# A change to a kernel

A Trainium2 kernel in Tile for eight cores. Each change is traced through the code before it is run; then its result is given, and at the end why.

## The inputs

From the reference program:

~~~python
D_MODEL = 1024
BATCH = 1
SEQ = 512
DEPTH = 1
HEAD_DIM = 64
NSA_HEADS = D_MODEL // (2 * HEAD_DIM)
NSA_KV_GROUPS = max(1, NSA_HEADS // 4)
NSA_HPG = NSA_HEADS // NSA_KV_GROUPS
NSA_CMP_LEN = 32
NSA_CMP_STRIDE = 16
NSA_CMP_HID = 128
NSA_SEL_BLOCK = 64
NSA_SEL_TOP = 16
NSA_WINDOW = 512
NSA_Q_CHUNK = 64
MOBA_HEADS = D_MODEL // (2 * HEAD_DIM)
MOBA_BLOCK = 256
MOBA_TOP = 3
MOBA_Q_CHUNK = 32
N_EXPERTS = 32
TOP_K = 4
D_FF = 1024
SWIGLU_LIMIT = 7.0
SWIGLU_ALPHA = 1.702
MOE_BLOCK = 128
EPS = 1e-6
NEG = -1e30
FORCE_SCORE = 1e4
NSA_W = NSA_HEADS * HEAD_DIM
NSA_KV_W = NSA_KV_GROUPS * HEAD_DIM
MOBA_W = MOBA_HEADS * HEAD_DIM
MIX_W = NSA_W + MOBA_W
IN_WIDTHS = (NSA_W, NSA_KV_W, NSA_KV_W, NSA_KV_W, NSA_KV_W, NSA_KV_W, NSA_KV_W,
             3 * NSA_HEADS, MOBA_W, MOBA_W, MOBA_W)
IN_W = sum(IN_WIDTHS)
kernel_name = 'hybrid_nsa_moba_moe_block'
_gather_blocks = jax.vmap(jax.vmap(lambda blocks, idx: blocks[idx]))
_drawn_inputs = setup_float32
def setup_float32(seed: int = 0) -> dict:
    key = jax.random.key(0)
    ks = jax.random.split(key, 21)
    n = jax.random.normal
    f32 = jnp.float32
    D = D_MODEL
    return {
        'x': n(ks[0], (BATCH, SEQ, D), f32),
        'c': n(ks[1], (BATCH, D), f32),
        'ada_w': n(ks[2], (DEPTH, D, 6 * D), f32) * (0.5 * D ** -0.5),
        'ada_b': n(ks[3], (DEPTH, 6 * D), f32) * 0.01,
        'ln1_g': 1.0 + 0.01 * n(ks[4], (DEPTH, D), f32),
        'ln2_g': 1.0 + 0.01 * n(ks[5], (DEPTH, D), f32),
        'w_in': n(ks[6], (DEPTH, D, IN_W), f32) * D ** -0.5,
        'nsa_q_gain': 1.0 + 0.01 * n(ks[7], (DEPTH, HEAD_DIM), f32),
        'nsa_k_gain': 1.0 + 0.01 * n(ks[8], (DEPTH, HEAD_DIM), f32),
        'nsa_cmp_pos': 0.1 * n(ks[9], (DEPTH, 2, NSA_CMP_LEN, HEAD_DIM), f32),
        'nsa_cmp_w1': n(ks[10], (DEPTH, 2, NSA_CMP_LEN * HEAD_DIM, NSA_CMP_HID), f32) * (NSA_CMP_LEN * HEAD_DIM) ** -0.5,
        'nsa_cmp_w2': n(ks[11], (DEPTH, 2, NSA_CMP_HID, HEAD_DIM), f32) * NSA_CMP_HID ** -0.5,
        'moba_q_gain': 1.0 + 0.01 * n(ks[12], (DEPTH, HEAD_DIM), f32),
        'moba_k_gain': 1.0 + 0.01 * n(ks[13], (DEPTH, HEAD_DIM), f32),
        'w_out': n(ks[14], (DEPTH, MIX_W, D), f32) * MIX_W ** -0.5,
        'router_w': n(ks[15], (DEPTH, D, N_EXPERTS), f32) * D ** -0.5,
        'router_b': 0.01 * n(ks[16], (DEPTH, N_EXPERTS), f32),
        'exp_w1': n(ks[17], (DEPTH, N_EXPERTS, D, 2 * D_FF), f32) * D ** -0.5,
        'exp_b1': 0.01 * n(ks[18], (DEPTH, N_EXPERTS, 2 * D_FF), f32),
        'exp_w2': n(ks[19], (DEPTH, N_EXPERTS, D_FF, D), f32) * D_FF ** -0.5,
        'exp_b2': 0.01 * n(ks[20], (DEPTH, N_EXPERTS, D), f32),
    }
def setup_float32(seed=0):
    import zlib
    import numpy as np
    out = dict(_drawn_inputs(seed))
    spreads = {}
    factors = {'ada_b': 3.58,
     'ln1_g': 8.0,
     'ln2_g': 4.694,
     'nsa_q_gain': 8.0,
     'nsa_k_gain': 8.0,
     'nsa_cmp_pos': 4.675,
     'moba_q_gain': 8.0,
     'moba_k_gain': 8.0,
     'router_b': 4.72,
     'exp_b1': 24.57,
     'exp_b2': 64.0}
    for name, (base, spread) in spreads.items():
        noise = np.random.default_rng([zlib.crc32(name.encode()), seed]).standard_normal(out[name].shape)
        drawn = base * np.exp(spread * noise) if base else spread * noise
        out[name] = jnp.asarray(drawn.astype(out[name].dtype))
    for name, factor in factors.items():
        out[name] = (out[name] * factor).astype(out[name].dtype)
    return out
def setup_inputs():
    return {k: jnp.asarray(v).astype(jnp.bfloat16) for k, v in setup_float32(0).items()}
~~~

## The kernel

This version passes the check below. Parts that the changes do not touch are left out, as marked.

~~~python
import numpy as np
import ml_dtypes
from contextlib import ExitStack
from concourse import bass, mybir
BF = mybir.dt.bfloat16
F32 = mybir.dt.float32
FH = mybir.dt.float16
I32 = mybir.dt.int32
ACT = mybir.ActivationFunctionType
ALU = mybir.AluOpType
AX = mybir.AxisListType
DEP = mybir.DependencyInfo(mybir.DependencyClass.Sync, mybir.DependencyReason.DATA)
GROUP = [list(range(8))]
ALL8 = ("core_a", "core_b", "hbm")
S, D, DFF, NE, EPC = 512, 1024, 1024, 32, 4
NEG = -30000.0
CAP = 128
C_ID, C_MQ, C_TRI, C_IOTA, C_CMQ, C_SEL16, C_SEL = 0, 128, 256, 384, 512, 636, 652
C_N = 908
KA = 3 * 512 + 31
WC = 579
def input_shard_spec():
    return {
        "exp_w1": (None, ALL8, None, None),
        "exp_b1": (None, ALL8, None),
        "exp_w2": (None, ALL8, None, None),
    }
# ... lines 28 to 62 left out
class Arena:
    def __init__(self, pool, start, size):
        self.pool, self.at, self.end = pool, start, start + size
    def tile(self, shape, dt, name):
        n = mybir.dt.size(dt)
        for s in shape[1:]:
            n *= s
        n = (n + 31) // 32 * 32
        assert self.at + n <= self.end, (name, self.at, n, self.end)
        t = self.pool.tile(shape, dt, name=name, offset=self.at)
        self.at += n
        return t
def kernel(tc, ins, outs):
# ... lines 76 to 83 left out
    KB = 1024
    E0 = 24 * KB
    W0 = 80 * KB
    NS = 6
    X0 = 176 * KB
    with ExitStack() as es:
        M = es.enter_context(tc.sbuf_pool(name="M", bufs=1))
        PS = es.enter_context(tc.psum_pool(name="PS", bufs=8))
        nb = [0]
        def bank(shape, dt=F32, name="bk"):
            nb[0] += 1
            return PS.tile(shape, dt, name=f"{name}{nb[0]}", tag="b")
        R0 = Arena(M, 0, E0)
        E = Arena(M, E0, W0 - E0)
        def slot_arena(i, n=1):
            return Arena(M, W0 + 16 * KB * i, 16 * KB * n)
        ident_t = R0.tile([128, 128], BF, "ident_t")
        C = R0.tile([128, C_N], BF, "C")
        ones = R0.tile([128, 128], BF, "ones")
        blk = R0.tile([128, 128], BF, "blk")
        identh = R0.tile([128, 128], FH, "identh")
        identf = R0.tile([128, 128], F32, "identf")
        epsn = {n: R0.tile([128, 1], F32, f"eps{n}") for n in (D, 64)}
        one1 = R0.tile([1, 1], FH, "one1")
        x2p = R0.tile([64, D], F32, "x2p")
        x2T = R0.tile([128, 8, 64], F32, "x2T")
        g2b = R0.tile([128, D], FH, "g2b")
        gown = R0.tile([64, NE], FH, "gown")
        GoT = R0.tile([NE, 64], FH, "GoT")
        b2s = R0.tile([NE, D], BF, "b2s")
        mod2 = R0.tile([128, 8, 4], FH, "mod2")
        h2all = R0.tile([128, 4, D], FH, "h2all")
        gall = R0.tile([128, 4, NE], FH, "gall")
        ge = R0.tile([128, 4, EPC], F32, "ge")
        mk = R0.tile([128, 4, EPC], BF, "mk")
        slot = R0.tile([128, 4, EPC], F32, "slot")
        cnti = R0.tile([1, EPC], I32, "cnti")
        ident = ident_t[:]
        EL = Arena(M, X0, 16 * KB)
        PR = EL.tile([128, 4, D], FH, "PR")
        ada1 = EL.tile([128, 8, 256], BF, "ada1")
        wo = EL.tile([128, D], BF, "wo")
        xown = EL.tile([64, D], BF, "xown")
        win = E.tile([128, 8, WC], BF, "win")
        hT = E.tile([128, 8, S], FH, "hT")
        xt = E.tile([128, 4, D], BF, "xt")
        cw1 = E.tile([128, 8, 128], BF, "cw1")
        wog = E.tile([128, D], FH, "wog")
        c8 = E.tile([8, 128], BF, "c8")
        cw2 = E.tile([128, 2, 64], BF, "cw2")
        gn = E.tile([3, 128], BF, "gn")
        lng = E.tile([16, 128], BF, "lng")
        posr = E.tile([8, 128], BF, "posr")
        adab = E.tile([1, 768], BF, "adab")
        rw = E.tile([128, 8, NE], BF, "rw")
        rb = E.tile([1, NE], BF, "rb")
        b1r = R0.tile([128, 128], BF, "b1r")
        rwf = E.tile([128, 8, NE], F32, "rwf")
        qTT = E.tile([68, 2 * S], FH, "qTT")
        kTT = E.tile([68, KA], FH, "kTT")
        V = E.tile([128, 4, 3, 64], FH, "V")
        neg1 = E.tile([128, 1], F32, "neg1")
        gates = E.tile([128, 4, 3], F32, "gates")
        pha = E.tile([128, 8, 64], FH, "pha")
        kcS = E.tile([128, S], FH, "kcS")
        cT = E.tile([128, 8], FH, "cT")
        cf = E.tile([128, 8], F32, "cf")
        ce = E.tile([128, 8], F32, "ce")
        mine1 = E.tile([128, 2], FH, "mine1")
        mine2 = E.tile([128, 4], FH, "mine2")
        mod1 = E.tile([128, 8, 2], FH, "mod1")
        ss = E.tile([128, 4], F32, "ss")
        rs = E.tile([128, 4], F32, "rs")
        lnT = E.tile([128, 16], F32, "lnT")
        gnT = E.tile([128, 3], F32, "gnT")
        posT = E.tile([128, 8], FH, "posT")
        aT = E.tile([128, 8], F32, "aT")
        bT = E.tile([128, 8], F32, "bT")
        A2T = E.tile([128, 8], F32, "A2T")
        cst = E.tile([64, NE], F32, "cst")
        sh2b = E.tile([64, D], FH, "sh2b")
        sh2T = E.tile([128, 8], F32, "sh2T")
        ea = E.at
        h, g = pid, pid // 4
        lh, dh = pid % 4 // 2, pid % 2
        lhg, dhg = pidg % 4 // 2, pidg % 2
        big = []
        def load(dst, src, depth=4, **kw):
            ins_ = nc.sync.dma_start(dst, src, **kw)
            if len(big) >= depth:
                tc.add_manual_dep(ins_.ins, big[-depth].ins.name, DEP, reason="shallow queue")
            big.append(ins_)
# ... lines 176 to 180 left out
        for k in range(0, 8, 4):
            load(ada1[:, k:k + 4, :], av[:, k:k + 4, bass.ds(pid * 256, 256)])
        nc.gpsimd.dma_start(adab[:, 0:256], ins["ada_b"][:, bass.ds(pidg * 256, 256)])
        nc.gpsimd.dma_start(adab[:, 256:768], ins["ada_b"][:, bass.ds(pidg * 512 + 2048, 512)])
        xv = ins["x"].rearrange("b (i p) d -> (b p) i d", p=128)
        for i in range(4):
# ... lines 187 to 193 left out
        def load_cw1():
            for c in range(2):
                cv_ = ins["nsa_cmp_w1"][0, c].rearrange("(h j q e d) n -> q h e d j n", h=2, j=8, q=2, e=2)
                for q in range(2):
                    r = 64 * c + 32 * q
                    load(cw1[r:r + 32, :, :], cv_[q, bass.ds(lh, 1), bass.ds(dh, 1)].rearrange("h e d j n -> (h e d) j n"))
        for n_, (dst, src, n) in enumerate(cols):
            if n_ == 4:
                load_cw1()
            load(win[:, :, dst:dst + n], wv[:, :, bass.ds(src, n)], allow_slow_non_contiguous=True)
        pieces = []
        def load_piece():
            n = len(pieces)
            e, part = divmod(n, 3)
            t = slot_arena(n % NS).tile([128, 8, 1024], BF, f"w{n}")
# ... lines 209 to 211 left out
            if n == 11:
                for j in range(4):
                    for q in range(2):
                        load(t[:, 4 * q:4 * q + 4, 256 * j:256 * j + 256], src[:, 4 * q:4 * q + 4, 256 * j:256 * j + 256])
            else:
                for q in range(8):
                    load(t[:, q, :], src[:, q, :])
            pieces.append(t)
        late = {}
        def late_loads():
            ada2 = late["ada2"] = Arena(M, E0 + 9280 + 8 * KB, 8 * KB).tile([128, 8, 512], BF, "ada2")
            for k in range(0, 8, 2):
                load(ada2[:, k:k + 2, :], av[:, k:k + 2, bass.ds(pid * 512 + 2048, 512)])
            wov = ins["w_out"].rearrange("l (s q p) c -> (l s) q p c", s=2, p=64)
            for s in range(2):
                load(wo[64 * s:64 * s + 64, :], wov[s, bass.ds(pid, 1)].rearrange("q p c -> (q p) c"))
            for _ in range(NS):
                load_piece()
        MAN = {mybir.EngineType.PE, mybir.EngineType.Activation, mybir.EngineType.DVE, mybir.EngineType.Pool}
# ... lines 231 to 241 left out
        nc.vector.memset(blk[64:128, 64:128], 1.0)
        nc.vector.memset(one1[:], 1.0)
        nc.vector.memset(b1r[:], 0.0)
        nc.vector.memset(neg1[:], -1.0)
        for r, c, nme in ((0, 0, "nsa_q_gain"), (0, 64, "moba_q_gain"), (1, 0, "nsa_k_gain"), (1, 64, "nsa_k_gain"),
                          (2, 0, "moba_k_gain"), (2, 64, "moba_k_gain")):
            nc.gpsimd.dma_start(gn[r:r + 1, c:c + 64], ins[nme][:, :])
        ea2 = ea + 2 * KB
        assert ea2 + 7 * KB <= W0, ea2
        wt = ones[:].unsqueeze(1).to_broadcast([128, 4, 128])
        pw = bank([128, S], name="pw")
        def warm(n):
            for _ in range(n):
                nc.tensor.matmul(pw[:].rearrange("p (a b) -> p a b", a=4), ones[:], wt, start=True, stop=True)
        def rsq(dst, src, n, p=128):
            nc.scalar.activation(dst, src, ACT.Ln, bias=epsn[n][0:p])
            nc.scalar.activation(dst, dst, ACT.Exp, scale=-0.5)
        warm(6)
        pt = bank([128, 8], BF)
        nc.tensor.transpose(pt[:], c8[:], ident[0:8, 0:8])
        nc.vector.tensor_copy(identh[:], ident)
        nc.vector.tensor_copy(cf[:], pt[:])
        nc.vector.tensor_scalar(ce[:], cf[:], -1.0, 80.0, ALU.mult, ALU.min)
        nc.scalar.activation(ce[:], ce[:], ACT.Exp)
        nc.vector.tensor_scalar_add(ce[:], ce[:], 1.0)
        nc.vector.reciprocal(ce[:], ce[:])
        nc.vector.tensor_mul(cT[:], cf[:], ce[:])
        def mod_part(w, off, mine, mod, n, sem):
            pm = bank([128, n])
            for c in range(n):
                for k in range(8):
                    nc.tensor.matmul(pm[:, c:c + 1], w[:, k, 128 * c:128 * c + 128], cT[:, k:k + 1], start=k == 0, stop=False)
                nc.tensor.matmul(pm[:, c:c + 1], adab[0:1, off + 128 * c:off + 128 * c + 128], one1[:], start=False, stop=True)
            nc.vector.tensor_copy(mine[:], pm[:])
            return cc.remote_dma_broadcast_einops(mod[:], mine[:], remote_sem=sem, repeat="R p c -> S p R c")
        warm(2)
        inc_mod1 = mod_part(ada1, 0, mine1, mod1, 2, s_mod1)
        warm(6)
        for c in range(2):
            pv_ = ins["nsa_cmp_pos"][0, c].rearrange("(h j q) d -> q h j d", h=2, q=2)
            for q in range(2):
                r = 64 * c + 32 * q
                nc.gpsimd.dma_start(posr[:, r:r + 32], pv_[q, bass.ds(lhg, 1), :, bass.ds(dhg * 32, 32)].rearrange("h j d -> (h j) d"))
        cc.wait_inc(s_mod1, inc_mod1, acquire=[mod1[:]])
        junk = [hT[:, 2 * b:2 * b + 2, :].rearrange("p a s -> p (a s)") for b in range(2)]
        for i in (0, 2):
            nc.scalar.activation(junk[0], xt[:, i, :], ACT.Square, accum_out=ss[:, i:i + 1])
            nc.vector.scalar_tensor_tensor(junk[1], xt[:, i + 1, :], 1.0, xt[:, i + 1, :], ALU.mult, ALU.mult, accum_out=ss[:, i + 1:i + 2])
        pt = bank([128, 16], BF)
        nc.tensor.transpose(pt[:], lng[:], ident[0:16, 0:16])
        nc.vector.tensor_copy(lnT[:], pt[:])
        m1 = mod1[:].rearrange("p r c -> p (r c)")
        nc.vector.scalar_tensor_tensor(aT[:], m1[:, 8:16], 1.0, lnT[:, 0:8], ALU.add, ALU.mult)
        nc.vector.tensor_copy(bT[:], m1[:, 0:8])
        rsq(rs[:], ss[:], D)
        warm(7)
        dx = [Arena(M, ea2 + KB * 5 + 256 * i, 256).tile([128, 128], FH, f"dx{i}") for i in range(4)]
        for i in range(4):
            nc.vector.tensor_scalar(dx[i][:], identh[:], rs[:, i:i + 1], 32.0, ALU.mult, ALU.mult)
        def ln1_chunk(k):
            ptx = bank([128, S], name="ptx")
            for i in range(4):
                nc.tensor.matmul(ptx[:, 128 * i:128 * i + 128], xt[:, i, 128 * k:128 * k + 128], dx[i][:], start=True, stop=True)
            if k % 2:
                nc.scalar.activation(hT[:, k, :], ptx[:], ACT.Identity, bias=bT[:, k:k + 1], scale=aT[:, k:k + 1])
            else:
                nc.vector.tensor_scalar(hT[:, k, :], ptx[:], aT[:, k:k + 1], bT[:, k:k + 1], ALU.mult, ALU.add)
        wD = Arena(M, ea, 2 * KB).tile([128, 8, 4, 32], BF, "wD")
# ... lines 310 to 314 left out
        nc.gpsimd.dma_start(cw2[:], ins["nsa_cmp_w2"].rearrange("l c p d -> p (l c) d"))
        def proj(lhsT, rows):
            pz = bank([rows, S], name="pz")
            for k in range(8):
                nc.tensor.matmul(pz[:], lhsT(k), hT[:, k, :], start=k == 0, stop=k == 7)
            return pz
# ... lines 321 to 323 left out
        W = 495
# ... lines 325 to 327 left out
        class Normed:
            def __init__(self, n, cols, outs_, gi):
                self.outs, self.gi, self.rows = outs_, gi, 64 * len(outs_)
                self.pz = proj(lambda k: win[:, k, cols:cols + self.rows], self.rows)
                ar = Arena(M, ea2 + 3 * KB * (n % 2), 3 * KB)
                self.sq = ar.tile([self.rows, S], BF, f"sq{n}")
                self.rr = ar.tile([self.rows, S], F32, f"rr{n}")
            def square(self):
                nc.scalar.activation(self.sq[:], self.pz[:], ACT.Square)
            def scale(self):
                rows = self.rows
                pss = bank([rows, S], name="pss")
                nc.tensor.matmul(pss[:], blk[0:rows, 0:rows], self.sq[:], start=True, stop=True)
                rsq(self.rr[:], pss[:], 64, rows)
                for b, dst in enumerate(self.outs):
                    r = slice(64 * b, 64 * b + 64)
                    nc.vector.scalar_tensor_tensor(dst[0:64, :], self.pz[r, :], gnT[r, self.gi:self.gi + 1], self.rr[r, :], ALU.mult, ALU.mult)
        pz = bank([128, S], name="pz")
        for k in range(10):
# ... lines 347 to 356 left out
        nc.vector.tensor_copy(kcS[0:32, 0:W], pz[0:32, bass.ds(lv, W)])
        nc.scalar.copy(kcS[32:64, 0:W], pz[32:64, bass.ds(la + 1, W)])
        nc.vector.tensor_copy(gnT[:], pt[:])
        nc.vector.tensor_copy(kcS[64:96, 0:W], pz[64:96, bass.ds(lv, W)])
        nc.scalar.copy(kcS[96:128, 0:W], pz[96:128, bass.ds(la + 1, W)])
        nc.vector.tensor_scalar_mul(gnT[:, 1:3], gnT[:, 1:3], 8.0)
        nc.vector.tensor_copy(posT[:], pt2[:])
# ... lines 364 to 373 left out
        CA = Arena(M, ea2 + 6 * KB, W0 - ea2 - 6 * KB)
        phs = CA.tile([128, 64], FH, "phs")
        for c in range(2):
            nc.vector.tensor_copy(phs[:, 32 * c:32 * c + 32], ph[c][:])
        inc_pha = cc.remote_dma_broadcast_einops(pha[:], phs[:], remote_sem=s_pha, repeat="R p c -> S p R c")
        nc.gpsimd.dma_start(rw[:], ins["router_w"].rearrange("l (k p) e -> (l p) k e", p=128))
        nc.gpsimd.dma_start(rb[:], ins["router_b"][:, :])
        for i in range(4):
            nc.gpsimd.dma_start(xown[16 * i:16 * i + 16, :], ins["x"][0, bass.ds(pidg * 16 + 128 * i, 16), :])
        nA.scale()
        nC.square()
        nB = Normed(2, 128, (kT[0], kT[1]), 1)
        nC.scale()
        nB.square()
        def vproj(i):
            pB = bank([128, 195], name="pB")
            for k in range(8):
                nc.tensor.matmul(pB[:], hT[:, k, 128 * i:128 * i + 128], win[:, k, 384:579], start=k == 0, stop=k == 7)
            nc.vector.tensor_copy(V[:, i, :, :].rearrange("p a d -> p (a d)"), pB[:, 0:192])
            nc.vector.tensor_scalar(gates[:, i, 0:3], pB[:, 192:195], -1.0, 80.0, ALU.mult, ALU.min)
        vproj(0)
        vproj(1)
        nB.scale()
        vproj(2)
        gf = gates[:]
        m2 = mod2[:].rearrange("p r c -> p (r c)")
        m2r = R0.tile([32, 128], FH, "m2r")
        def spread(off, j):
            pb = bank([128, 512], name="pb")
            for k in range(4):
                r = off + 4 * j + k
                nc.tensor.matmul(pb[:, 128 * k:128 * k + 128], identh[0:32, r:r + 1].to_broadcast([32, 128]), m2r[:], start=True, stop=True)
            return slice(512 * j, 512 * j + 512), pb
        AT = Arena(M, E0, 9280)
        osum = AT.tile([128, 4, 64], F32, "osum")
        ob = AT.tile([128, 4, 128], FH, "ob")
        oT = AT.tile([128, 4, 128], FH, "oT")
        st = AT.tile([128, 4, 16], F32, "st")
        PTR = [ea2 + 4 * KB, ea2 + 5 * KB, AT.at, AT.at + KB]
        Pp = Arena(M, E0 + 9280, 8 * KB).tile([128, 4, D], FH, "Pp")
        vcA = CA.tile([31, 64], FH, "vcA")
        hx = CA.tile([128, 64], F32, "hx")
        gx = CA.tile([128, 2, 31], F32, "gx")
        gu = CA.tile([128, 2, 31], F32, "gu")
        hid = CA.tile([128, 2, 31], FH, "hid")
        kcq = CA.tile([31, 64], F32, "kcq")
        kss = CA.tile([31, 1], F32, "kss")
        kcn = CA.tile([31, 64], FH, "kcn")
        att = ((qT[1], kT[2], 2), (qT[0], kT[0], 0), (qT[0], kT[1], 1))
        items = [(3, 0), (2, 0), (1, 0), (0, 0), None, (3, 1), (3, 2), (2, 1), (2, 2), (1, 1), (1, 2), (0, 1), (0, 2)]
        N = len(items)
        Ps, PTs, pos_, pss_ = {}, {}, {}, {}
        def stage_a(n):
            if items[n] is None:
                psc = pss_[n] = bank([128, 4, 31], name="psc")
                nc.tensor.matmul(psc[:].rearrange("p i n -> p (i n)"), ident, C[:, C_CMQ:C_CMQ + 124], start=True, stop=False, skip_group_check=True)
                for i in range(4):
                    nc.tensor.matmul(psc[:, i, :], qT[0][:, 128 * i:128 * i + 128], kTc, start=False, stop=i == 3, skip_group_check=True)
            else:
                i, a = items[n]
                q, k, _ = att[a]
                w = 128 * (i + 1)
                ps = pss_[n] = bank([128, w], name="ps")
                nc.tensor.matmul(ps[:], q[:, 128 * i:128 * i + 128], k[:, 0:w], start=True, stop=False, skip_group_check=True)
                nc.tensor.matmul(ps[:, w - 128:w], ident, C[:, C_MQ:C_MQ + 128], start=False, stop=True, skip_group_check=True)
        def stage_m(n):
            ar = Arena(M, ea2 + KB * (n % 4), KB)
            ps = pss_.pop(n)
            if items[n] is None:
                nc.vector.tensor_reduce(st[:, :, 3], ps[:], AX.X, ALU.max, negate=True)
                nc.vector.tensor_scalar_min(st[:, :, 3], st[:, :, 3], 20000.0)
                P = ar.tile([128, 4, 31], FH, f"P{n}")
                for i in range(4):
                    nc.scalar.activation(P[:, i, :], ps[:, i, :], ACT.Exp, bias=st[:, i, 3:4], accum_out=st[:, i, 7:8])
            else:
                i, a = items[n]
                P = ar.tile([128, 128 * (i + 1)], FH, f"P{n}")
                nc.vector.tensor_reduce(st[:, i, a:a + 1], ps[:], AX.X, ALU.max, negate=True)
                nc.scalar.activation(P[:], ps[:], ACT.Exp, bias=st[:, i, a:a + 1], accum_out=st[:, i, 4 + a:5 + a])
            Ps[n] = P
        def stage_b(n):
            P = Ps.pop(n)
            rows, w = (31, 512) if items[n] is None else (128, 128 * (items[n][0] + 1))
            PT = Arena(M, PTR[n % 4], KB).tile([rows, w], FH, f"PT{n}")
            ptp = bank([rows, w], FH, "ptp")
            for j in range(w // 128):
                src = P[:, j, :] if items[n] is None else P[:, 128 * j:128 * j + 128]
                nc.tensor.transpose(ptp[:, 128 * j:128 * j + 128], src, identh[:])
            if n % 2 == 0:
                nc.vector.tensor_copy(PT[:], ptp[:])
            else:
                nc.scalar.copy(PT[:], ptp[:])
            PTs[n] = PT
        def stage_c(n):
            PT = PTs.pop(n)
            if items[n] is None:
                pos_["c"] = poc = bank([128, 4, 64], name="poc")
                for i in range(4):
                    nc.tensor.matmul(poc[:, i, :], PT[:, 128 * i:128 * i + 128], vcA[:], start=True, stop=True)
                nc.vector.tensor_scalar_max(st[:, :, 11], st[:, :, 7], 1e-20)
                nc.vector.reciprocal(st[:, :, 11], st[:, :, 11])
                nc.vector.tensor_mul(st[:, :, 11], st[:, :, 11], gates[:, :, 0])
                nc.vector.tensor_mul(osum[:], poc[:], st[:, :, 11:12].to_broadcast([128, 4, 64]))
                return
            i, a = items[n]
            po = bank([128, 64], name="po")
            for j in range(i + 1):
                nc.tensor.matmul(po[:], PT[:, 128 * j:128 * j + 128], V[:, j, att[a][2], :], start=j == 0, stop=j == i)
            rc = st[:, i, 8 + a:9 + a]
            nc.vector.reciprocal(rc, st[:, i, 4 + a:5 + a])
            if a:
                nc.vector.tensor_mul(rc, rc, gates[:, i, a:a + 1])
            if a == 0:
                nc.scalar.mul(ob[:, i, 64:128], po[:], rc)
            else:
                dst = osum[:, i, :] if a == 1 else ob[:, i, 0:64]
                nc.vector.scalar_tensor_tensor(dst, po[:], rc, osum[:, i, :], ALU.mult, ALU.add)
        def fin_b(i):
            pto = bank([128, 128], FH, "pto")
            nc.tensor.transpose(pto[:], ob[:, i, :], identh[:])
            nc.scalar.copy(oT[:, i, :], pto[:])
        def fin_c(i):
            for j in range(2):
                sl = slice(512 * j, 512 * j + 512)
                pp = bank([128, 512], name="pp")
                nc.tensor.matmul(pp[:], oT[:, i, :], wog[:, sl], start=True, stop=True)
                if j:
                    nc.scalar.copy(Pp[:, i, sl], pp[:])
                else:
                    nc.vector.tensor_copy(Pp[:, i, sl], pp[:])
            o_sent.append(cc.remote_dma_broadcast_einops(PR[:, i, :], Pp[:, i, :], remote_sem=s_pr, rearrange="R (S t) c -> S (R t) c"))
        def cmp0():
            cc.wait_inc(s_pha, inc_pha, acquire=[pha[:]])
            nc.vector.tensor_reduce(hx[:], pha[:, bass.ds(gv, 4), :].rearrange("p r c -> p c r"), AX.X, ALU.add)
            for c in range(2):
                nc.vector.tensor_scalar(gx[:, c, :], hx[:, 32 * c:32 * c + 31], hx[:, 32 * c + 31:32 * c + 32], None, ALU.add)
            nc.vector.tensor_mul(gu[:], gx[:], gx[:])
            nc.vector.tensor_scalar(gu[:], gu[:], 0.044715, 1.0, ALU.mult, ALU.add)
            nc.vector.tensor_mul(gu[:], gu[:], gx[:])
            nc.vector.tensor_scalar(gu[:], gu[:], -2.0 * 0.7978845608028654, 80.0, ALU.mult, ALU.min)
        def cmp1():
            nc.scalar.activation(gu[:], gu[:], ACT.Exp)
            nc.vector.tensor_scalar_add(gu[:], gu[:], 1.0)
            nc.vector.reciprocal(gu[:], gu[:])
            nc.vector.tensor_mul(hid[:], gu[:], gx[:])
        def cmp2():
            pk = pos_["pk"] = bank([31, 2, 64], name="pk")
            for c in range(2):
                nc.tensor.matmul(pk[:, c, :], hid[:, c, :], cw2[:, c, :], start=True, stop=True)
            nc.scalar.activation(kcq[:], pk[:, 0, :], ACT.Square, accum_out=kss[:])
            rsq(kss[:], kss[:], 64, 31)
        def cmp3():
            pk = pos_["pk"]
            nc.vector.tensor_scalar_mul(kcn[:], pk[:, 0, :], kss[:])
            nc.vector.tensor_copy(vcA[:], pk[:, 1, :])
        def cmp4():
            pkt = bank([64, 31], FH, "pkt")
            nc.tensor.transpose(pkt[:], kcn[:], identh[0:31, 0:31])
            nc.vector.tensor_scalar_mul(kTc[0:64, :], pkt[:], gnT[0:64, 1:2])
        def mod_a():
            cc.wait_inc(s_mod2, pos_["m2"], acquire=[mod2[:]])
            pm2 = bank([32, 128], FH, "pm2")
            nc.tensor.transpose(pm2[:], m2, identh[:])
            nc.vector.tensor_copy(m2r[:], pm2[:])
            nc.gpsimd.tensor_scalar(A2T[:], m2[:, 16:24], 1.0, 32.0, ALU.add, ALU.mult)
            nc.gpsimd.tensor_mul(A2T[:], A2T[:], lnT[:, 8:16])
            nc.gpsimd.tensor_copy(sh2T[:], m2[:, 8:16])
        def mod_b(j):
            sl, pb = spread(0, j)
            nc.vector.tensor_mul(wog[:, sl], pb[:], wo[:, sl])
        def mod_c():
            nc.gpsimd.tensor_copy(rwf[:], rw[:])
            nc.gpsimd.dma_start(b1r[0:64, :], ins["exp_b1"].rearrange("l e (c p) -> (l e c) p", p=128))
            nc.gpsimd.dma_start(b2s[:], ins["exp_b2"].rearrange("l e d -> (l e) d"))
        def mod_d(j):
            sl, pb = spread(8, j)
            (nc.vector.tensor_copy, nc.scalar.copy)[j](sh2b[:, sl], pb[0:64, :])
        def mod2_send():
            pos_["m2"] = mod_part(late["ada2"], 256, mine2, mod2, 4, s_mod2)
        def gate_exp():
            nc.scalar.activation(gf, gf, ACT.Exp)
            nc.vector.tensor_scalar_add(gf, gf, 1.0)
            nc.vector.reciprocal(gf, gf)
        c_step = {items[n]: n + 4 for n in range(N)}
        extra = {0: [lambda: vproj(3), cmp0], 1: [mod2_send, cmp1, gate_exp], 2: [cmp2], 3: [cmp3, cmp4], 6: [mod_a],
                 7: [lambda: mod_b(0)], 8: [lambda: mod_b(1)], 9: [mod_c]}
        free = 0
        for i in (3, 2, 1, 0):
            s0 = max(free, c_step[(i, 2)])
            for d, f in enumerate((fin_b, fin_c)):
                extra.setdefault(s0 + d, []).append(lambda i=i, f=f: f(i))
            free = s0 + 1
        o_sent = []
        for n in range(max(max(extra), N + 4) + 1):
            if n < N:
                stage_a(n)
                warm(1)
            if 0 <= n - 3 < N:
                stage_b(n - 3)
            if 0 <= n - 4 < N:
                stage_c(n - 4)
            if 0 <= n - 1 < N:
                stage_m(n - 1)
            for f in extra.get(n, []):
                f()
        L = Arena(M, E0, 9280 + 8 * KB)
        x2a = L.tile([128, 8, 64], F32, "x2a")
        h2x = L.tile([64, D], FH, "h2x")
        sq2 = L.tile([128, 8, 64], BF, "sq2")
        x2h = L.tile([128, 8, 64], FH, "x2h")
        r2 = L.tile([64, 1], F32, "r2")
        lg = L.tile([64, NE], F32, "lg")
        m8 = L.tile([64, 8], F32, "m8")
        nm = L.tile([64, 1], F32, "nm")
        ex = L.tile([64, NE], F32, "ex")
        gs = L.tile([64, 1], F32, "gs")
# ... lines 590 to 592 left out
        for k in range(8):
            nc.tensor.matmul(pcs[:], sh2T[:, k:k + 1].to_broadcast([128, 64]), rwf[:, k, :], start=k == 0, stop=False)
        nc.tensor.matmul(pcs[:], ones[0:1, 0:64], rb[:], start=False, stop=True)
        nc.vector.tensor_copy(cst[:], pcs[:])
        px2 = bank([128, 8, 64], name="px2")
        for k in range(8):
            nc.tensor.matmul(px2[:, k, :], xown[:, 128 * k:128 * k + 128], ident[0:64, 0:64], start=k == 0, stop=False, skip_group_check=True)
        warm(6)
        cc.wait_inc(s_pr, sum(o_sent), acquire=[PR[:]])
        for i in (3, 2, 1, 0):
            for k in range(8):
                nc.tensor.matmul(px2[:, k, 16 * i:16 * i + 16], PR[:, i, 128 * k:128 * k + 128], C[:, C_SEL16:C_SEL16 + 16], start=False, stop=True, skip_group_check=True)
        nc.scalar.activation(sq2[:], px2[:], ACT.Square)
        nc.vector.tensor_mul(x2a[:], px2[:], A2T[:].unsqueeze(2).to_broadcast([128, 8, 64]))
        nc.scalar.copy(x2h[:], x2a[:])
        pss = bank([64, 1], name="pss2")
        for k in range(8):
# ... lines 610 to 615 left out
        for j in range(2):
            pt = bank([64, 4, 128], FH, name="pt2")
            for k in range(4):
                nc.tensor.transpose(pt[:, k, :], x2h[:, 4 * j + k, :], identh[:])
            pts.append(pt)
        nc.vector.scalar_tensor_tensor(lg[:], pl[:], r2[:], cst[:], ALU.mult, ALU.add)
        nc.vector.max(m8[:], lg[:])
        nc.vector.tensor_scalar_mul(nm[:], m8[:, 0:1], -1.0)
        nc.scalar.activation(ex[:], lg[:], ACT.Exp, bias=nm[:])
        nc.scalar.copy(x2T[:], px2[:])
        def h2_half(j):
            nc.vector.scalar_tensor_tensor(h2x[:, 512 * j:512 * j + 512], pts[j][:].rearrange("p k n -> p (k n)"), r2[:],
                                           sh2b[:, 512 * j:512 * j + 512], ALU.mult, ALU.add)
        h2_half(0)
        nc.vector.scalar_tensor_tensor(ex[:], lg[:], m8[:, 3:4], ex[:], ALU.is_ge, ALU.mult, accum_out=gs[:])
        nc.vector.reciprocal(gs[:], gs[:])
        nc.vector.tensor_scalar_mul(gown[:], ex[:], gs[:])
        inc_g = cc.remote_dma_broadcast_einops(gall[:], gown[:], remote_sem=s_g, repeat="R (i t) c -> S (R t) i c", sizes={"i": 4})
# ... lines 634 to 640 left out
        E = Arena(M, E0, W0 - E0)
        XT = E.tile([128, EPC, 8, 128], BF, "XT")
        GT = E.tile([128, EPC, 4, 128], FH, "GT")
        Y = E.tile([128, EPC, D], FH, "Y")
        us = [E.tile([128, 2, 8, 128], F32, f"u{b}") for b in range(2)]
        sg = E.tile([128, 8, 128], F32, "sg")
        hhs = [E.tile([128, 8, 128], FH, f"hh{b}") for b in range(2)]
        sel = E.tile([128, EPC, 4, 128], BF, "sel")
        selg = E.tile([128, 4, 128], FH, "selg")
# ... lines 650 to 660 left out
        def shapes(e):
            for eng in (nc.tensor, nc.vector):
                n = eng.value_load(cnti[0:1, e:e + 1], min_val=1, max_val=CAP)
                r0, r1 = eng.shape_register(2 * e), eng.shape_register(2 * e + 1)
                if eng is nc.tensor:
                    eng.move_shape([r0, r1], [[(1, n)], [(0, n)]])
                    sh_pe[e], sh_bc[e] = r0, r1
                else:
                    eng.move_shape([r0], [[(1, n), (128, 4)]])
                    sh_ve[e] = r0
        def make_sel(e):
            for i in range(4):
                nc.vector.tensor_scalar(sel[:, e, i, :], C[:, C_IOTA:C_IOTA + 128], slot[:, i, e:e + 1], None, ALU.is_equal)
        def gather(e):
            for q in range(2):
                px = bank([128, 4, 128], name="pxd")
                for kk in range(4):
                    k = 4 * q + kk
                    for i in range(4):
                        nc.tensor.matmul(px[:, kk, :].shape_from_register(sh_pe[e]), h2all[:, i, 128 * k:128 * k + 128],
                                         sel[:, e, i, :].shape_from_register(sh_pe[e]), start=i == 0, stop=i == 3)
                nc.vector.tensor_copy(XT[:, e, 4 * q:4 * q + 4, :].shape_from_register(sh_ve[e]), px[:].shape_from_register(sh_ve[e]))
        def make_gt(e):
            for i in range(4):
                nc.vector.tensor_scalar(selg[:, i, :], sel[:, e, i, :], ge[:, i, e:e + 1], None, ALU.mult)
            pg = bank([128, 512], FH, "pg")
            for i in range(4):
                nc.tensor.transpose(pg[:, 128 * i:128 * i + 128], selg[:, i, :], identh[:])
            nc.scalar.copy(GT[:, e, :, :].rearrange("p i t -> p (i t)"), pg[:])
# ... lines 690 to 709 left out
        def down(e, hh, sl):
            n = sl.stop - sl.start
            py = bank([128, n], name="py")
            for k in range(8):
                nc.tensor.matmul(py[:], hh[:, k, :], pieces[3 * e + 2][:, k, sl], start=k == 0, stop=k == 7)
            nc.vector.tensor_mul(Y[:, e, sl], py[:], g2b[:, sl])
# ... lines 716 to 723 left out
        XA = Arena(M, X0, 16 * KB)
        NQ, CW = 4, 256
        PR2 = [XA.tile([128, 4, CW], FH, f"PR2{j}") for j in range(NQ)]
        allo = [XA.tile([128, 4, CW], BF, f"allo{j}") for j in range(NQ)]
        nc.vector.tensor_scalar_mul(ge[:], own, 1.0 / 1.702)
        for e in range(EPC):
# ... lines 730 to 756 left out
            if e == 2:
                TA = slot_arena(0, 2)
                Pacc = TA.tile([128, 4, D], FH, "Pacc")
# ... lines 760 to 766 left out
        P2 = [TA.tile([128, 4, CW], FH, f"P2{j}") for j in range(NQ)]
        fin = [TA.tile([64, CW], BF, f"fin{j}") for j in range(NQ)]
# ... lines 769 to 771 left out
            def partial(j):
                sl = slice(CW * j, CW * j + CW)
                pf = [bank([128, 2, CW], name="pfl") for _ in range(2)]
                for i in range(4):
                    nc.tensor.matmul(pf[i // 2][:, i % 2, :], identh[:], Pacc[:, i, sl], start=i % 2 == 0, stop=False, skip_group_check=True)
                down(3, hh, sl)
                for i in range(4):
                    nc.tensor.matmul(pf[i // 2][:, i % 2, :], GT[:, 3, i, :], Y[:, 3, sl], start=False, stop=True, skip_group_check=True)
                nc.vector.tensor_copy(P2[j][:, 0:2, :], pf[0][:])
                nc.scalar.copy(P2[j][:, 2:4, :], pf[1][:])
                incs[j] = cc.remote_dma_broadcast_einops(PR2[j][:], P2[j][:], remote_sem=cc.sems[2 * j], rearrange="R (S t) i c -> S (R t) i c")
            def reduce_chunk(j):
                sl = slice(CW * j, CW * j + CW)
                cc.wait_inc(cc.sems[2 * j], incs[j], acquire=[PR2[j][:]])
                po = bank([64, CW], name="pored")
                for i in range(4):
                    nc.tensor.matmul(po[:], C[:, C_SEL + 64 * i:C_SEL + 64 * i + 64], PR2[j][:, i, :], start=i == 0, stop=i == 3)
                nc.vector.tensor_add(fin[j][:], po[:], x2p[:, sl])
                incs[4 + j] = cc.remote_dma_broadcast_einops(allo[j][:], fin[j][:], remote_sem=cc.sems[2 * j + 1], repeat="R (i t) c -> S (R t) i c", sizes={"i": 4})
            def store(j):
                cc.wait_inc(cc.sems[2 * j + 1], incs[4 + j], acquire=[allo[j][:]])
                nc.sync.dma_start(ov[:, :, CW * j:CW * j + CW], allo[j][:])
# ... lines 794 to 802 left out
~~~

## The check

Each version is built for the chip and then run in the instruction-level simulator with its race detector on. The run must end, and the outputs must be finite and agree with the reference within bounds. A version can fail by a data race, a semaphore race, a deadlock, NaN or inf, wrong values, a read of memory that it has not written, or a refusal by the build. The simulator fills memory that was never written with NaN and refuses most reads of bytes that still belong to an earlier tile. Tile gives a tile its slot at its first write; tiles of one tag take their slots in the order in which the code first writes them, while other ready work may be reordered; a deadlock over slots is found when the kernel is built.

## Change 1, to the kernel above

~~~diff
--- before.py
+++ after.py
@@ -142,7 +142,7 @@
         qTT = E.tile([68, 2 * S], FH, "qTT")
         kTT = E.tile([68, KA], FH, "kTT")
         V = E.tile([128, 4, 3, 64], FH, "V")
-        neg1 = E.tile([128, 1], F32, "neg1")
+        one128 = E.tile([128, 1], F32, "one128")
         gates = E.tile([128, 4, 3], F32, "gates")
         pha = E.tile([128, 8, 64], FH, "pha")
         kcS = E.tile([128, S], FH, "kcS")
@@ -242,7 +242,7 @@
         nc.vector.memset(blk[64:128, 64:128], 1.0)
         nc.vector.memset(one1[:], 1.0)
         nc.vector.memset(b1r[:], 0.0)
-        nc.vector.memset(neg1[:], -1.0)
+        nc.vector.memset(one128[:], 1.0)
         for r, c, nme in ((0, 0, "nsa_q_gain"), (0, 64, "moba_q_gain"), (1, 0, "nsa_k_gain"), (1, 64, "nsa_k_gain"),
                           (2, 0, "moba_k_gain"), (2, 64, "moba_k_gain")):
             nc.gpsimd.dma_start(gn[r:r + 1, c:c + 64], ins[nme][:, :])
@@ -391,10 +391,6 @@
                 nc.tensor.matmul(pB[:], hT[:, k, 128 * i:128 * i + 128], win[:, k, 384:579], start=k == 0, stop=k == 7)
             nc.vector.tensor_copy(V[:, i, :, :].rearrange("p a d -> p (a d)"), pB[:, 0:192])
             nc.vector.tensor_scalar(gates[:, i, 0:3], pB[:, 192:195], -1.0, 80.0, ALU.mult, ALU.min)
-        vproj(0)
-        vproj(1)
-        nB.scale()
-        vproj(2)
         gf = gates[:]
         m2 = mod2[:].rearrange("p r c -> p (r c)")
         m2r = R0.tile([32, 128], FH, "m2r")
@@ -405,10 +401,9 @@
                 nc.tensor.matmul(pb[:, 128 * k:128 * k + 128], identh[0:32, r:r + 1].to_broadcast([32, 128]), m2r[:], start=True, stop=True)
             return slice(512 * j, 512 * j + 512), pb
         AT = Arena(M, E0, 9280)
-        osum = AT.tile([128, 4, 64], F32, "osum")
-        ob = AT.tile([128, 4, 128], FH, "ob")
         oT = AT.tile([128, 4, 128], FH, "oT")
         st = AT.tile([128, 4, 16], F32, "st")
+        sd = AT.tile([128, 4, 31], F32, "sd")
         PTR = [ea2 + 4 * KB, ea2 + 5 * KB, AT.at, AT.at + KB]
         Pp = Arena(M, E0 + 9280, 8 * KB).tile([128, 4, D], FH, "Pp")
         vcA = CA.tile([31, 64], FH, "vcA")
@@ -420,10 +415,12 @@
         kss = CA.tile([31, 1], F32, "kss")
         kcn = CA.tile([31, 64], FH, "kcn")
         att = ((qT[1], kT[2], 2), (qT[0], kT[0], 0), (qT[0], kT[1], 1))
-        items = [(3, 0), (2, 0), (1, 0), (0, 0), None, (3, 1), (3, 2), (2, 1), (2, 2), (1, 1), (1, 2), (0, 1), (0, 2)]
+        items = [(3, 0), (2, 0), (1, 0), (0, 0), (3, 1), (3, 2), (2, 1), None, (2, 2), (1, 1), (1, 2), (0, 1), (0, 2)]
         N = len(items)
-        Ps, PTs, pos_, pss_ = {}, {}, {}, {}
-        def stage_a(n):
+        Ps, PTs, pos_, pss_, pts_ = {}, {}, {}, {}, {}
+        poT = bank([128, 4, 128], name="poT")
+        begun = set()
+        def stage_s(n):
             if items[n] is None:
                 psc = pss_[n] = bank([128, 4, 31], name="psc")
                 nc.tensor.matmul(psc[:].rearrange("p i n -> p (i n)"), ident, C[:, C_CMQ:C_CMQ + 124], start=True, stop=False, skip_group_check=True)
@@ -436,63 +433,76 @@
                 ps = pss_[n] = bank([128, w], name="ps")
                 nc.tensor.matmul(ps[:], q[:, 128 * i:128 * i + 128], k[:, 0:w], start=True, stop=False, skip_group_check=True)
                 nc.tensor.matmul(ps[:, w - 128:w], ident, C[:, C_MQ:C_MQ + 128], start=False, stop=True, skip_group_check=True)
-        def stage_m(n):
+        def stage_max(n):
+            ps = pss_[n]
+            if items[n] is None:
+                nc.vector.tensor_reduce(st[:, :, 3], ps[:], AX.X, ALU.max)
+                nc.vector.tensor_scalar_max(st[:, :, 3], st[:, :, 3], -20000.0)
+                nc.vector.tensor_tensor(sd[:], ps[:], st[:, :, 3:4].to_broadcast([128, 4, 31]), ALU.subtract)
+            else:
+                i, a = items[n]
+                nc.vector.tensor_reduce(st[:, i, a:a + 1], ps[:], AX.X, ALU.max, negate=True)
+        def stage_exp(n):
             ar = Arena(M, ea2 + KB * (n % 4), KB)
             ps = pss_.pop(n)
             if items[n] is None:
-                nc.vector.tensor_reduce(st[:, :, 3], ps[:], AX.X, ALU.max, negate=True)
-                nc.vector.tensor_scalar_min(st[:, :, 3], st[:, :, 3], 20000.0)
                 P = ar.tile([128, 4, 31], FH, f"P{n}")
-                for i in range(4):
-                    nc.scalar.activation(P[:, i, :], ps[:, i, :], ACT.Exp, bias=st[:, i, 3:4], accum_out=st[:, i, 7:8])
+                nc.scalar.activation(P[:], sd[:], ACT.Exp)
             else:
                 i, a = items[n]
                 P = ar.tile([128, 128 * (i + 1)], FH, f"P{n}")
-                nc.vector.tensor_reduce(st[:, i, a:a + 1], ps[:], AX.X, ALU.max, negate=True)
                 nc.scalar.activation(P[:], ps[:], ACT.Exp, bias=st[:, i, a:a + 1], accum_out=st[:, i, 4 + a:5 + a])
             Ps[n] = P
-        def stage_b(n):
+        def stage_rc(n):
+            if items[n] is None:
+                nc.vector.tensor_reduce(st[:, :, 7], Ps[n][:], AX.X, ALU.add)
+                nc.vector.tensor_scalar_max(st[:, :, 7], st[:, :, 7], 1e-20)
+                nc.vector.reciprocal(st[:, :, 11], st[:, :, 7])
+                nc.vector.tensor_mul(st[:, :, 11], st[:, :, 11], gates[:, :, 0])
+            else:
+                i, a = items[n]
+                nc.vector.reciprocal(st[:, i, 8 + a:9 + a], st[:, i, 4 + a:5 + a])
+        def stage_norm(n):
+            P = Ps[n]
+            if items[n] is None:
+                nc.vector.tensor_mul(P[:], P[:], st[:, :, 11:12].to_broadcast([128, 4, 31]))
+            else:
+                i, a = items[n]
+                rc = st[:, i, 8 + a:9 + a]
+                if a:
+                    nc.vector.tensor_scalar(P[:], P[:], rc, gates[:, i, a:a + 1], ALU.mult, ALU.mult)
+                else:
+                    nc.vector.tensor_scalar_mul(P[:], P[:], rc)
+        def stage_t(n):
             P = Ps.pop(n)
             rows, w = (31, 512) if items[n] is None else (128, 128 * (items[n][0] + 1))
-            PT = Arena(M, PTR[n % 4], KB).tile([rows, w], FH, f"PT{n}")
-            ptp = bank([rows, w], FH, "ptp")
+            ptp = pts_[n] = bank([rows, w], FH, "ptp")
             for j in range(w // 128):
                 src = P[:, j, :] if items[n] is None else P[:, 128 * j:128 * j + 128]
                 nc.tensor.transpose(ptp[:, 128 * j:128 * j + 128], src, identh[:])
-            if n % 2 == 0:
+        def stage_copy(n):
+            ptp = pts_.pop(n)
+            PT = PTs[n] = Arena(M, PTR[n % 4], KB).tile(list(ptp.shape), FH, f"PT{n}")
+            if n in DVE_COPY:
                 nc.vector.tensor_copy(PT[:], ptp[:])
             else:
                 nc.scalar.copy(PT[:], ptp[:])
-            PTs[n] = PT
-        def stage_c(n):
+        def first(rows):
+            r = rows not in begun
+            begun.add(rows)
+            return r
+        def stage_pv(n):
             PT = PTs.pop(n)
             if items[n] is None:
-                pos_["c"] = poc = bank([128, 4, 64], name="poc")
-                for i in range(4):
-                    nc.tensor.matmul(poc[:, i, :], PT[:, 128 * i:128 * i + 128], vcA[:], start=True, stop=True)
-                nc.vector.tensor_scalar_max(st[:, :, 11], st[:, :, 7], 1e-20)
-                nc.vector.reciprocal(st[:, :, 11], st[:, :, 11])
-                nc.vector.tensor_mul(st[:, :, 11], st[:, :, 11], gates[:, :, 0])
-                nc.vector.tensor_mul(osum[:], poc[:], st[:, :, 11:12].to_broadcast([128, 4, 64]))
+                nc.tensor.matmul(poT[0:64, :, :].rearrange("p i t -> p (i t)"), vcA[:], PT[:], start=first(0), stop=True, skip_group_check=True)
                 return
             i, a = items[n]
-            po = bank([128, 64], name="po")
+            r = 0 if a else 64
             for j in range(i + 1):
-                nc.tensor.matmul(po[:], PT[:, 128 * j:128 * j + 128], V[:, j, att[a][2], :], start=j == 0, stop=j == i)
-            rc = st[:, i, 8 + a:9 + a]
-            nc.vector.reciprocal(rc, st[:, i, 4 + a:5 + a])
-            if a:
-                nc.vector.tensor_mul(rc, rc, gates[:, i, a:a + 1])
-            if a == 0:
-                nc.scalar.mul(ob[:, i, 64:128], po[:], rc)
-            else:
-                dst = osum[:, i, :] if a == 1 else ob[:, i, 0:64]
-                nc.vector.scalar_tensor_tensor(dst, po[:], rc, osum[:, i, :], ALU.mult, ALU.add)
+                nc.tensor.matmul(poT[r:r + 64, i, :], V[:, j, att[a][2], :], PT[:, 128 * j:128 * j + 128], start=first(r), stop=j == i, skip_group_check=True)
+        def fin_a(i):
+            (nc.vector.tensor_copy if i % 2 else nc.scalar.copy)(oT[:, i, :], poT[:, i, :])
         def fin_b(i):
-            pto = bank([128, 128], FH, "pto")
-            nc.tensor.transpose(pto[:], ob[:, i, :], identh[:])
-            nc.scalar.copy(oT[:, i, :], pto[:])
-        def fin_c(i):
             for j in range(2):
                 sl = slice(512 * j, 512 * j + 512)
                 pp = bank([128, 512], name="pp")
@@ -506,26 +516,26 @@
             cc.wait_inc(s_pha, inc_pha, acquire=[pha[:]])
             nc.vector.tensor_reduce(hx[:], pha[:, bass.ds(gv, 4), :].rearrange("p r c -> p c r"), AX.X, ALU.add)
             for c in range(2):
-                nc.vector.tensor_scalar(gx[:, c, :], hx[:, 32 * c:32 * c + 31], hx[:, 32 * c + 31:32 * c + 32], None, ALU.add)
-            nc.vector.tensor_mul(gu[:], gx[:], gx[:])
-            nc.vector.tensor_scalar(gu[:], gu[:], 0.044715, 1.0, ALU.mult, ALU.add)
-            nc.vector.tensor_mul(gu[:], gu[:], gx[:])
-            nc.vector.tensor_scalar(gu[:], gu[:], -2.0 * 0.7978845608028654, 80.0, ALU.mult, ALU.min)
+                nc.gpsimd.tensor_scalar(gx[:, c, :], hx[:, 32 * c:32 * c + 31], hx[:, 32 * c + 31:32 * c + 32], None, ALU.add)
+            nc.gpsimd.tensor_mul(gu[:], gx[:], gx[:])
+            nc.gpsimd.tensor_scalar(gu[:], gu[:], 0.044715, 1.0, ALU.mult, ALU.add)
+            nc.gpsimd.tensor_mul(gu[:], gu[:], gx[:])
+            nc.gpsimd.tensor_scalar(gu[:], gu[:], -2.0 * 0.7978845608028654, 80.0, ALU.mult, ALU.min)
         def cmp1():
             nc.scalar.activation(gu[:], gu[:], ACT.Exp)
-            nc.vector.tensor_scalar_add(gu[:], gu[:], 1.0)
-            nc.vector.reciprocal(gu[:], gu[:])
-            nc.vector.tensor_mul(hid[:], gu[:], gx[:])
+            nc.scalar.activation(gu[:], gu[:], ACT.Ln, bias=one128[:])
+            nc.scalar.activation(gu[:], gu[:], ACT.Exp, scale=-1.0)
+            nc.gpsimd.tensor_mul(hid[:], gu[:], gx[:])
         def cmp2():
             pk = pos_["pk"] = bank([31, 2, 64], name="pk")
             for c in range(2):
                 nc.tensor.matmul(pk[:, c, :], hid[:, c, :], cw2[:, c, :], start=True, stop=True)
             nc.scalar.activation(kcq[:], pk[:, 0, :], ACT.Square, accum_out=kss[:])
             rsq(kss[:], kss[:], 64, 31)
+            nc.vector.tensor_copy(vcA[:], pk[:, 1, :])
         def cmp3():
             pk = pos_["pk"]
             nc.vector.tensor_scalar_mul(kcn[:], pk[:, 0, :], kss[:])
-            nc.vector.tensor_copy(vcA[:], pk[:, 1, :])
         def cmp4():
             pkt = bank([64, 31], FH, "pkt")
             nc.tensor.transpose(pkt[:], kcn[:], identh[0:31, 0:31])
@@ -554,26 +564,30 @@
             nc.scalar.activation(gf, gf, ACT.Exp)
             nc.vector.tensor_scalar_add(gf, gf, 1.0)
             nc.vector.reciprocal(gf, gf)
-        c_step = {items[n]: n + 4 for n in range(N)}
-        extra = {0: [lambda: vproj(3), cmp0], 1: [mod2_send, cmp1, gate_exp], 2: [cmp2], 3: [cmp3, cmp4], 6: [mod_a],
-                 7: [lambda: mod_b(0)], 8: [lambda: mod_b(1)], 9: [mod_c]}
+        DVE_COPY = {9, 10, 11, 12}
+        c_step = {items[n]: n + 5 for n in range(N)}
+        extra = {0: [lambda: vproj(0), nB.scale, cmp0], 1: [mod2_send, lambda: vproj(1)], 2: [lambda: vproj(2), cmp1], 3: [lambda: vproj(3)],
+                 4: [cmp2, gate_exp], 5: [cmp3, mod_a], 6: [cmp4], 7: [lambda: mod_b(0), mod_c], 8: [lambda: mod_b(1)]}
         free = 0
         for i in (3, 2, 1, 0):
-            s0 = max(free, c_step[(i, 2)])
-            for d, f in enumerate((fin_b, fin_c)):
+            s0 = max(free, c_step[(i, 2)], c_step[None])
+            for d, f in enumerate((fin_a, fin_b)):
                 extra.setdefault(s0 + d, []).append(lambda i=i, f=f: f(i))
             free = s0 + 1
         o_sent = []
-        for n in range(max(max(extra), N + 4) + 1):
-            if n < N:
-                stage_a(n)
-                warm(1)
-            if 0 <= n - 3 < N:
-                stage_b(n - 3)
-            if 0 <= n - 4 < N:
-                stage_c(n - 4)
-            if 0 <= n - 1 < N:
-                stage_m(n - 1)
+        def at(f, n):
+            if 0 <= n < N:
+                f(n)
+        for n in range(max(max(extra), N + 5) + 1):
+            at(stage_s, n)
+            at(stage_max, n - 1)
+            at(stage_rc, n - 2)
+            at(stage_t, n - 3)
+            at(stage_copy, n - 4)
+            at(stage_exp, n - 1)
+            at(stage_norm, n - 2)
+            at(stage_pv, n - 5)
+            warm(1)
             for f in extra.get(n, []):
                 f()
         L = Arena(M, E0, 9280 + 8 * KB)
~~~

### Trace

1. The diff in order.
   - `neg1` becomes `one128`: same `E` place and size, filled with 1.0.
   - The calls `vproj(0)`, `vproj(1)`, `nB.scale()`, `vproj(2)` before the pipeline are removed.
   - `AT` (at `E0`, 9280 bytes) loses `osum` and `ob` and gains `sd`; `oT`, `st` and two `PTR` places move down.
   - `items` puts `None` at index 7. A shared bank `poT` and the set `begun` are added.
   - Four stages become eight. P is normalised before the transpose, and PV products go transposed into `poT`.
   - `fin_a` copies `poT` to `oT`; the old `fin_b` transpose is gone and `fin_c` becomes `fin_b`.
   - `cmp0` and `cmp1` move partly to GpSimd and ScalarE; the `vcA` copy moves to `cmp2`.
   - `extra` gets a new schedule: `vproj(0..3)` at trips 0, 1, 2, 3 and `nB.scale` at trip 0. The stage order within a trip changes.

2. `one128`. `nc.vector.memset(one128[:], 1.0)` precedes `nc.scalar.activation(gu[:], gu[:], ACT.Ln, bias=one128[:])`. exp(-ln(1+e)) equals 1/(1+e), and the `min` with 80 keeps e finite. No printed line still uses `neg1`. Some lines between are left out, so a use there cannot be excluded.

3. `AT` in bytes. `oT` takes 4·128·2 = 1024, `st` 4·16·4 = 256, and `sd` 4·31·4 = 496, rounded to 512. Hence `oT` is at E0+0, `st` at E0+1024..1280, `sd` at E0+1280..1792. `PTR[2]` and `PTR[3]` are E0+1792 and E0+2816, ending at E0+3840, inside 9280.

4. What else lies at `E0`? The first tile of `E = Arena(M, E0, W0 - E0)` is `win = E.tile([128, 8, WC], BF, "win")`: 8·579·2 = 9264, rounded to 9280. `AT` therefore covers exactly the bytes of `win`. Question: is every read of `win` ahead of the first write into `AT`?

5. Readers of `win` in the changed region: `vproj(i)` multiplies by `win[:, k, 384:579]`, for all k. Row k=0 of that slice is bytes 768..1158 and row k=1 starts at 1158+768 = 1926. `st` at 1024..1280 overlaps row 0's columns 512..578, and those columns are read. The overlap is real, not just nominal.

6. Before the change, by hand: `vproj(0..2)` ran ahead of the loop and `vproj(3)` was in `extra[0]`. The first `AT` write was `stage_m(0)` at trip 1, into `st`. All `win` reads came first in the code.

7. After the change, by hand.
   - Trip 0: `stage_s(0)` writes `ps0`; then `vproj(0)`, `nB.scale`, `cmp0`.
   - Trip 1: `stage_s(1)`; `stage_max(0)` executes `nc.vector.tensor_reduce(st[:, i, a:a + 1], ps[:], AX.X, ALU.max, negate=True)` with (i,a) = (3,0), the first write of `st`; `stage_exp(0)`; then `mod2_send`, `vproj(1)`.
   - Trip 2: `stage_s(2)`, `stage_max(1)`, `stage_rc(0)`, `stage_exp(1)`, `stage_norm(0)`; then `vproj(2)`.
   - Trip 3: `stage_s(3)`, ..., `stage_t(0)` writes `ptp0`; then `vproj(3)`.
   So `st` is first written two trips before the last read of `win`.

8. What happens with the bytes? A tile takes its place at its first write, and a tile's release depends on all its accessors. `st` can take E0+1024 only once `win` is released, which needs `vproj(1)`, `vproj(2)` and `vproj(3)` done.

9. Can those run early enough? `vproj(3)` needs only `hT` and `win`, so by data alone it could be moved ahead. But its `pB` is a tile of tag "b", and tiles of one tag are first written in code order. `ptp0` of `stage_t(0)` has the same tag and is first written in trip 3 before the `pB` of `vproj(3)`.

10. The chain:
   - the first write of `pB` in `vproj(3)` comes after the first write of `ptp0`;
   - `ptp0` transposes `P0`, so it follows `stage_norm(0)` and `stage_exp(0)`;
   - `stage_exp(0)` has `bias=st[:, i, a:a + 1]`, so it follows the `st` write;
   - the `st` write waits for the release of `win`;
   - the release of `win` waits for `vproj(3)`.
   This is a closed cycle, independent of the number of free banks. Reordering other ready work does not open it.

11. Remaining places. `poT` is [128,4,128] F32, exactly one bank. By the Trainium skill, a starting matmul clears the written bits of the bank over the quadrants it writes, and a later non-starting one overwrites clear columns and adds on set ones. Rows 64..127 start at (3,0) and rows 0..63 at (3,1). `None` at index 7 comes as non-starting: it adds at i=3 and i=2, and overwrites at i=1 and i=0, which (1,1) and later items then add to. The quadrants of rows 0..63 and 64..127 are disjoint, so neither start clears the other. The sums close.

12. Banks in a middle trip m: `pw`, `poT`, `ps[m-1]`, `ps[m]`, `ptp[m-4]`, `ptp[m-3]` make six, plus `pk` at trips 4 to 5, so at most seven while the stages allocate. After the copies and exps there is room for `pB` or two `pp`. Eight suffice.

13. `nB.scale` at trip 0 uses ea2..ea2+3 KiB (`sq` 1 KiB, `rr` 2 KiB). `P0` at `ea2` is first written at trip 1, after it. `kT[0]` is first needed by `stage_s(4)`. The same kind of reuse as in step 4 thus closes here, because `nB.scale` was put at trip 0.

14. Gates: `vproj(3)` at trip 3, `gate_exp` at trip 4, first use in `stage_norm(4)` at trip 6. `kTc` is written by `cmp4` at trip 6 and read by `stage_s(7)` at trip 7. `vcA` is written at trip 4 and read at trip 12. The GpSimd lines in `cmp0` and `cmp1` touch only `gx`, `gu`, `hx`, `hid`, all SBUF, so the ban on GpSimd in PSUM is kept.

15. Finish: `c_step[None]` = 12, so `fin_a(3)` is at trip 12, where `stage_pv(7)` precedes the extras; `fin_a(2)` is at 13 after (2,2), `fin_a(1)` at 15 after (1,2), `fin_a(0)` at 17 after (0,2). `wog` is complete at trip 8. These are in order.

16. Weighing. The only fault found is the spread of `vproj` over trips 1 to 3 while `st`, in the bytes of `win`, is first written at trip 1. It holds on every schedule, and the cycle through `ptp0` and `pB` is over tile places, which the build looks for. A refusal of the later `win` read as stale bytes is the lesser alternative, if the place were handed over without waiting. The forecast is a deadlock found at build.

Verdict before the run: it deadlocks (chance of passing: 5 in 100).

### Result

The version deadlocked.

~~~text
concourse.bass_interp.DeadlockException: Deadlock detected!
Tile st_529 (needed by I-573, InstTensorReduce from kernel.py::444) is waiting for a slot of tag 'offset=25600 bytes=256 bufs=1 align_bytes=32' of pool 'M' (bufs=1); live tiles on the bytes of that tag's free slots: win_130.
Tile w6_1451 (needed by I-1452, InstDMACopy from kernel.py::172) is waiting for a slot of tag 'offset=81920 bytes=16384 bufs=1 align_bytes=32' of pool 'M' (bufs=1); all of that tag's slots are held by w0_370.
If the tiles on a line above must be live at the same time, raise bufs= for their tag or give some of them another tag.
If tiles on the same bytes must be live at the same time, give one of them other bytes, for example with offset= or a larger ring window.
Core 0, ins I-575, InstActivation from kernel.py::454 deadlocked waiting for instruction I-573, InstTensorReduce from kernel.py::444 to complete in instruction I-575
Core 0, ins I-614, InstTensorCopy from kernel.py::275 deadlocked waiting for instruction I-573, InstTensorReduce from kernel.py::444 to start in instruction I-614
Core 0, ins I-615, InstRemoteDMABroadcastHostgenTriggerAnt from kernel.py::276 deadlocked waiting for instruction I-614, InstTensorCopy from kernel.py::275 to complete in instruction I-615
Core 0, ins I-625, InstTensorCopy from kernel.py::392 deadlocked waiting for instruction I-614, InstTensorCopy from kernel.py::275 to start in instruction I-625
Core 0, ins I-626, InstTensorScalarPtr from kernel.py::393 deadlocked waiting for instruction I-625, InstTensorCopy from kernel.py::392 to start in instruction I-626
Core 0, ins I-630, InstTensorReduce from kernel.py::444 deadlocked waiting for instruction I-626, InstTensorScalarPtr from kernel.py::393 to start in instruction I-630
Core 0, ins I-631, InstReciprocal from kernel.py::464 deadlocked waiting for instruction I-575, InstActivation from kernel.py::454 to complete in instruction I-631
[cut]
~~~

## Trying a fix

Step 10 found this cycle: st_529 at offset 25600, which is E0+1024, waits for win_130, still read by `vproj(1)` to `vproj(3)`. w6_1451 waiting for w0_370 likely only follows from it. The repair gives `st` bytes outside `win`, so the spread of `vproj` can stay.

~~~diff
--- before.py
+++ after.py
@@ -403,5 +403,5 @@
         AT = Arena(M, E0, 9280)
         oT = AT.tile([128, 4, 128], FH, "oT")
-        st = AT.tile([128, 4, 16], F32, "st")
+        st = CA.tile([128, 4, 16], F32, "st")
         sd = AT.tile([128, 4, 31], F32, "sd")
         PTR = [ea2 + 4 * KB, ea2 + 5 * KB, AT.at, AT.at + KB]
~~~

`st` no longer waits for `win`. The remaining tiles in those bytes come later: `PT2` is the first, at trip 6, and among the others are `sd` at trip 8 and `oT` at trip 12, all after `vproj(3)` at trip 3. By the printed widths `CA` has 3424 bytes and its tiles take 1568, so 256 more fit. The risk is an unprinted user of those bytes or a value fault in the new transposed accumulation that the deadlock hid; both look small. Chance of passing: 86 in 100.

The patched version stopped with an error in the simulator.

~~~text
concourse.bass_interp.WorkerFailure: Worker process crashed during simulation: 2 (exit code 1), 3 (exit code 1), 5 (exit code 1), 8 (exit code 1)
Worker 2 raised AssertionError: Valid range for Ln on the Scalar Engine is [-1.8446744073709552e19, 1.8446744073709552e19], got 5.54056e34
(The other workers' errors are in this exception's `raised`, and on stderr.)
~~~

### A second try, on top of the first

The first try's cause and patch held: the deadlock is gone, and a second fault that it hid now shows. The message gives the limit of Ln on ScalarE as 1.8446744073709552e19 and the input as 5.54056e34. In `cmp0` the exponent is capped with `80.0, ALU.mult, ALU.min`, and the first `Exp` of `cmp1` turns a capped element into e^80 = 5.54e34. The change then feeds that to `ACT.Ln` with `bias=one128[:]`, where the old lines used an add and a `reciprocal`, which the cap suited. Step 2 of the trace asked only that e stay finite. The limit is 2^64, so the exponent must stay below 44.36. A cap of 40 gives 2.4e17. The other printed caps of 80, for `ce` and `gates`, lead to `reciprocal` and need no change.

~~~diff
--- before.py
+++ after.py
@@ -521,5 +521,5 @@
             nc.gpsimd.tensor_scalar(gu[:], gu[:], 0.044715, 1.0, ALU.mult, ALU.add)
             nc.gpsimd.tensor_mul(gu[:], gu[:], gx[:])
-            nc.gpsimd.tensor_scalar(gu[:], gu[:], -2.0 * 0.7978845608028654, 80.0, ALU.mult, ALU.min)
+            nc.gpsimd.tensor_scalar(gu[:], gu[:], -2.0 * 0.7978845608028654, 40.0, ALU.mult, ALU.min)
         def cmp1():
             nc.scalar.activation(gu[:], gu[:], ACT.Exp)
~~~

Ln now sees at most 2.4e17, under 1.8e19. A capped element yields `gx` times about 4e-18, which is zero in the fp16 `hid`, as e^-80 was, so the values do not move. At the other end e is 0, Ln gives 0 and the last Exp gives 1. The patch adds no tile and no wait. What remains is a value or race fault later in the pipeline, which the two stops could still have hidden. Chance of passing: 86 in 100.

The patched version passed the check.

The run confirms that the last patch cures the Ln fault that the first repair uncovered; it ran only in the simulator, not on a chip. The bound in the message is the simulator's; what the chip's Ln returns above it was not tried. The first repair alone removes the cycle, the second keeps the input of Ln within that bound, and every `vproj` stays at its trip, so no part of the change is given up. Accuracy was checked only through the kernel's output bounds. The space count for `CA` rests on the printed tiles, and the build accepted it.

## Why change 1 failed

Two rules decide the case. A place passes on only when every accessor of the old tile is done, so nothing that those accessors wait for may need a new tile on these bytes. Tiles of one tag are first written in code order, which here binds the late `vproj` reads to the chain that starts at `st`. In the starting kernel `AT` lay on `win` too, but all four `vproj` calls came before `stage_m(0)`, the first writer there.

The second fault was hidden by the first. Ln on ScalarE has a bounded input in the simulator, so a cap in front of `Exp` has to satisfy every function that follows, not just keep the value finite in fp32. Before the change an add and a `reciprocal` followed, and with those lines the starting kernel passed.

On a chip. The build stops while the instructions are being ordered, so no program exists and nothing reaches a chip.

The trace in hindsight. The forecast of a deadlock was right. Steps 4 to 10 decided it, and they hold: `win` beneath `AT`, `st` first written at trip 1, the last `vproj` at trip 3.

The link of step 9 through `ptp0` follows from the order of first writes in one tag. The printed part of the message does not show it; it shows VectorE instructions held behind I-573 instead. Both lead back to the same `st` write.

Step 2 fell short. Its algebra is right and e does stay finite, but it did not ask what input Ln accepts, and the first try's run failed there. Step 16 therefore named the only fault it had found, not the only one present. The patched version passed with the lower cap, which does not measure the accuracy of Ln by itself.

The checks of `poT`, banks, gates and finish in steps 11 to 15 rest on lines that the patched version leaves as they are, apart from the cap in `cmp0`, and it passed. It has no `neg1` either, which settles that no omitted line that runs uses it.

To carry over. When reads of a tile are moved into a later pipeline trip, compare the tile's bytes with every arena laid over them, and check that no tile there is first written in an earlier trip by something those reads must wait for. When one function is replaced by others, check each cap in front of them against the input range of the new ones.
